# A change to a kernel

A Trainium2 kernel in Tile for eight cores. Each change is traced through the code before it is run; then its result is given, and at the end why.

## The inputs

From the reference program:

~~~python
D_MODEL = 1024
BATCH = 1
SEQ = 1024
DEPTH = 1
D_ATTN = D_MODEL // 2
HEAD_DIM_A = 64
N_HEADS_A = D_ATTN // HEAD_DIM_A
DILATED_BRANCHES = ((128, 1), (512, 4), (2048, 16))
BAND_BLOCK = 128
D_MLSTM = D_MODEL // 2
N_HEADS_M = 4
HEAD_DIM_M = D_MLSTM // N_HEADS_M
CONV_WIDTH = 4
MLSTM_CHUNK = 128
D_MIX = D_ATTN + D_MLSTM
PROJ_WIDTHS = (D_ATTN, D_ATTN, D_ATTN, D_MLSTM, D_MLSTM, D_MLSTM, N_HEADS_M, N_HEADS_M)
N_EXPERTS = 32
TOP_K = 4
D_EXPERT = D_MODEL
SWIGLU_LIMIT = 7.0
SWIGLU_ALPHA = 1.702
MOE_BLOCK = 128
DEEPNORM_ALPHA = (2 * DEPTH) ** 0.25
DEEPNORM_BETA = (8 * DEPTH) ** -0.25
LN_EPS = 1e-5
RMS_EPS = 1e-6
kernel_name = "hymba_dilated_mlstm_moe_deepnorm"
~~~

The reference program's inputs, by name, type and shape, before any split over the cores:

~~~text
x: bfloat16 [1, 1024, 1024]
w_in: bfloat16 [1, 1024, 3080]
conv_w: bfloat16 [1, 4, 512]
conv_b: bfloat16 [1, 512]
w_mq: bfloat16 [1, 4, 128, 128]
w_mk: bfloat16 [1, 4, 128, 128]
b_igate: bfloat16 [1, 4]
b_fgate: bfloat16 [1, 4]
mnorm_g: bfloat16 [1, 512]
w_out: bfloat16 [1, 1024, 1024]
ln1_g: bfloat16 [1, 1024]
ln1_b: bfloat16 [1, 1024]
w_router: bfloat16 [1, 1024, 32]
b_router: bfloat16 [1, 32]
w_gate: bfloat16 [1, 32, 1024, 1024]
b_gate: bfloat16 [1, 32, 1024]
w_up: bfloat16 [1, 32, 1024, 1024]
b_up: bfloat16 [1, 32, 1024]
w_down: bfloat16 [1, 32, 1024, 1024]
b_down: bfloat16 [1, 32, 1024]
ln2_g: bfloat16 [1, 1024]
ln2_b: bfloat16 [1, 1024]
~~~

## The kernel

This version passes the check below. Parts that the changes do not touch are left out, as marked.

~~~python
import numpy as np
import concourse.bass as bass
from concourse import mybir
BF = mybir.dt.bfloat16
F32 = mybir.dt.float32
U32 = mybir.dt.uint32
I32 = mybir.dt.int32
CAP = 256
SYNC = mybir.DependencyInfo(mybir.DependencyClass.Sync, mybir.DependencyReason.SCHED_ONLY)
ALU = mybir.AluOpType
ACT = mybir.ActivationFunctionType
AX = mybir.AxisListType
ALPHA = 2.0 ** 0.25
NEG = -1.0e30
GROUPS = [list(range(8))]
def input_shard_spec():
    ab = ("core_a", "core_b")
    abh = ("core_a", "core_b", "hbm")
    return {
        "conv_w": (None, None, ab),
        "conv_b": (None, ab),
        "w_mq": (None, ab, None, None),
# ... lines 23 to 49 left out
    perm2 = [(f == 4 * (p % 32) + r) for r in range(4)]
    perm3 = [(f == 8 * (p % 16) + b) for b in range(8)]
    own2 = (np.arange(4)[None, :] == p // 32)
    own3 = (np.arange(8)[None, :] == p // 16)
# ... lines 54 to 59 left out
DBG = {}
DBGT = {}
def kernel(tc, ins, outs):
# ... lines 63 to 67 left out
    hall = nc.dram_tensor("hall", [1280, 1024], BF)
    ypart = [nc.dram_tensor(f"ypart{i}", [1280, 512], BF) for i in range(2)]
# ... lines 70 to 72 left out
    pid = nc.partition_id()
    hd = pid // 2
    def dump(name, ap):
        if name in DBGT:
            nc.sync.dma_start(out=DBGT[name][tuple(slice(None) for _ in DBGT[name].shape)], in_=ap)
    with tc.sbuf_pool(name="wpool", bufs=4) as wpool, tc.sbuf_pool(name="keep", bufs=1) as keep:
# ... lines 79 to 82 left out
        def ps(dt=F32, shape=None):
            return psp.tile(shape or [128, 512], dt, name="ps", tag="ps")
        NM = 768
        idt = keep.tile([128, 128], BF, name="idt")
        cb = keep.tile([128, cbf_np.shape[1]], BF, name="cb")
        cf = keep.tile([128, cf_np.shape[1]], F32, name="cf")
        idb = idt[:]
# ... lines 90 to 96 left out
        ones_o = cb[:, 1024:1152]
        iota_c = cb[:, 1152:1408]
        vals = cb[:, 1408:1568].rearrange("p (r e v) -> p r e v", e=4, v=5)
        own2 = cb[:, 1568:1572]
        own3 = cb[:, 1572:1580]
        perm2 = cb[:, 1580:2092].rearrange("p (r f) -> p r f", r=4)
        perm3 = cb[:, 2092:3116].rearrange("p (r f) -> p r f", r=8)
        idf = cf[:, 0:128]
        tri_f = cf[:, 128:256]
        ones_f = cf[:, 256:384]
# ... lines 107 to 109 left out
        xo = keep.tile([128, 1024], BF, name="xo")
        g1 = keep.tile([128, 1024], BF, name="g1")
        b1 = keep.tile([128, 1024], BF, name="b1")
        g2 = keep.tile([128, 1024], BF, name="g2")
        b2 = keep.tile([128, 1024], BF, name="b2")
        brt = keep.tile([128, 32], BF, name="brt")
        cols = keep.tile([128, 128], F32, name="cols")
        hres = keep.tile([128, 1024], F32, name="hres")
        hb = keep.tile([128, 1024], BF, name="hb")
        gts = keep.tile([128, 32], F32, name="gts")
        gall = keep.tile([128, 8, 32], F32, name="gall")
        V = keep.tile([128, 8, 4, 5], BF, name="V")
        epsl = keep.tile([128, 1], F32, name="epsl")
        nc.vector.memset(epsl[:], 1e-5)
        mix = tc.sbuf_pool(name="mix", bufs=1)
        mx_ = mix.__enter__()
# ... lines 126 to 134 left out
        s2p = s2c.__enter__()
        def b2t(shape, name):
            return b2p.tile(shape, BF, name=name, tag="b2")
        def f4t(shape, name):
            return f4p.tile(shape, F32, name=name, tag="f4")
        nc.scalar.preload_act_table_set("natural_log_exp_and_others")
        nc.sync.dma_start(out=idt[:], in_=cid_d[:, :])
        rows = mx_.tile([128, 128], BF, name="rows")
        nc.gpsimd.memset(rows[:], 0.0)
        xs = b16p.tile([128, 8, 1024], BF, name="xs", tag="b16")
        xT = b16p.tile([128, 8, 1024], BF, name="xT", tag="b16")
        ws = mx_.tile([128, 8, 392], BF, name="ws")
        def wcol(c0, n, o):
            src = w_in[0, :, bass.ds(c0, n)].rearrange("(k p) c -> p k c", p=128)
            nc.sync.dma_start(out=ws[:, :, o:o + n], in_=src, allow_slow_non_contiguous=True)
        def xload(t):
            nc.sync.dma_start(out=xs[:, t, :], in_=x[0, 128 * t:128 * (t + 1), :])
# ... lines 152 to 165 left out
        big = mx_.tile([128, 2], BF, name="big")
# ... lines 167 to 172 left out
        wmqk = mx_.tile([128, 2, 128], BF, name="wmqk")
        nc.sync.dma_start(out=wmqk[:, 0, :], in_=ins["w_mq"][0, 0])
        nc.sync.dma_start(out=wmqk[:, 1, :], in_=ins["w_mk"][0, 0])
        wom = mx_.tile([128, 8, 512], BF, name="wom")
        nc.sync.dma_start(out=wom[:], in_=w_in[0, :, 2560:3072].rearrange("(k p) c -> p k c", p=128))
        nc.sync.dma_start(out=cb[:, NM:], in_=cbf_d[:, NM:])
        wr = mx_.tile([128, 8, 32], BF, name="wr")
# ... lines 180 to 182 left out
        def xpose(t):
            p = ps(BF, [128, 8, 128])
            for d in range(8):
                nc.tensor.transpose(p[:, d, :], xs[:, t, 128 * d:128 * d + 128], idb)
            (nc.vector.tensor_copy if t % 2 else nc.scalar.copy)(xT[:, :, 128 * t:128 * t + 128], p[:])
        def proj(o, n, h):
            p = ps()
            for d in range(8):
                nc.tensor.matmul(p[0:n, :], ws[:, d, o:o + n], xT[:, d, 512 * h:512 * h + 512], start=d == 0, stop=d == 7)
            return p
        xm = b2t([128, 1028], "xm")
        nc.vector.memset(xm[:, 0:4], 0.0)
        dg = mx_.tile([128, 4, 128], BF, name="dg")
# ... lines 196 to 203 left out
        g1c = cols[:, 100:108]
        b1c = cols[:, 108:116]
        qT = b2t([65, 1024], "qT")
# ... lines 207 to 209 left out
        def qkproj(h):
            p = proj(0, 128, h)
            nc.scalar.copy(qT[0:64, 512 * h:512 * h + 512], p[0:64, :])
            nc.vector.tensor_copy(kT[0:64, 512 * h:512 * h + 512], p[64:128, :])
# ... lines 214 to 226 left out
        gi = mx_.tile([128, 8], F32, name="gi")
        gf = mx_.tile([128, 8], F32, name="gf")
        bigf = mx_.tile([128, 2], F32, name="bigf")
# ... lines 230 to 232 left out
        wo = b16p.tile([128, 8, 1024], BF, name="wo", tag="b16")
        nc.sync.dma_start(out=wo[0:64], in_=ins["w_out"][0, 0:512, :].rearrange("(s p) c -> p s c", p=64))
        nc.sync.dma_start(out=wo[64:128], in_=ins["w_out"][0, 512:1024, :].rearrange("(s p) c -> p s c", p=64))
        for tl, nm in ((g1, "ln1_g"), (b1, "ln1_b"), (g2, "ln2_g"), (b2, "ln2_b")):
# ... lines 237 to 243 left out
        def load_w(i, pool):
            dmas = []
            e, nm = i // 3, ("w_gate", "w_up", "w_down")[i % 3]
            w = pool.tile([128, 8, 1024], BF, name="wt", tag="wt")
            for hf in range(2):
                dmas.append(nc.sync.dma_start(out=w[:, 4 * hf:4 * hf + 4, :],
                                              in_=ins[nm][0, e, 512 * hf:512 * hf + 512, :].rearrange("(k p) c -> p k c", p=128)))
            wts[e, nm] = w
            return dmas
        for i in range(4):
            load_w(i, wpool)
        lf = mx_.tile([128, 8], F32, name="lf")
        t1 = mx_.tile([128, 8], F32, name="t1")
        nc.vector.scalar_tensor_tensor(t1[:], gf[:], -1.0, gf[:], ALU.mult, ALU.min)
        nc.scalar.activation(t1[:], t1[:], ACT.Exp)
        nc.scalar.activation(t1[:], t1[:], ACT.Ln, bias=1.0)
        nc.vector.scalar_tensor_tensor(lf[:], gf[:], 0.0, t1[:], ALU.min, ALU.subtract)
        pG = ps(F32, [128, 8])
        nc.tensor.matmul(pG[:], tri_f, lf[:], start=True, stop=False, skip_group_check=True)
        for c in range(7):
            nc.tensor.matmul(pG[:, c + 1:8], ones_f, lf[:, c:c + 1].to_broadcast([128, 7 - c]), start=False, stop=c == 6, skip_group_check=True)
        G = mx_.tile([128, 8], F32, name="G")
        nc.vector.tensor_copy(G[:], pG[:])
        bj = mx_.tile([128, 8], F32, name="bj")
        nc.vector.tensor_tensor(bj[:], gi[:], G[:], ALU.subtract)
        mxs = mx_.tile([128, 24], BF, name="mxs")
        def s4(tl, r, b0, n):
            return tl[:, bass.ds(r + 512 * b0, n, step=4)]
        def s8(tl, b):
            return tl[:, bass.ds(b, 128, step=8)]
        def score(o, q, k, mask, first):
            nc.tensor.matmul(o, idb, mask, start=first, stop=False, skip_group_check=True)
            nc.tensor.matmul(o, q, k, start=False, stop=True, skip_group_check=True)
# ... lines 277 to 300 left out
        for g in range(2):
            p = ps(F32, [128, 4, 128])
            for i in range(4):
                b = 4 * g + i
                score(p[:, i, :], s8(qT, b), s8(kT, b), m_blk, i == 0)
            nc.vector.reduce_max(mxs[:, 16 + 4 * g:20 + 4 * g], p[:], axis=AX.X)
        xcT = b2t([128, 1024], "xcT")
        for h in range(2):
            pc = ps()
            for w in range(4):
                nc.tensor.matmul(pc[:], dg[:, w, :], xm[:, 1 + w + 512 * h:1 + w + 512 * h + 512], start=w == 0, stop=w == 3)
            nc.scalar.activation(xcT[:, 512 * h:512 * h + 512], pc[:], ACT.Silu, bias=cols[:, 120:121])
        vT = b2t([128, 1024], "vT")
        for h in range(2):
            p = proj(128, 128, h)
            (nc.scalar.copy if h else nc.vector.tensor_copy)(vT[:, 512 * h:512 * h + 512], p[:])
        xTo = b2t([128, 8, 128], "xTo")
        nc.vector.tensor_copy(xTo[:], xT[:, :, bass.ds(pid * 128, 128)])
        pm = ps(F32, [128, 4, 128])
        for g in range(4):
            for d in range(8):
                nc.tensor.matmul(pm[:, g, :], wom[:, d, 128 * g:128 * g + 128], xTo[:, d, :], start=d == 0, stop=d == 7)
        tho = s2p.tile([128, 4, 128], F32, name="tho", tag="s2")
        last_tanh = nc.scalar.activation(tho[:], pm[:], ACT.Tanh, scale=0.5)
        with tc.issue_after(last_tanh.ins):
            nc.scalar.preload_act_table_set("natural_log_exp_and_others")
        mgf = mx_.tile([128, 4], F32, name="mgf")
        nc.vector.tensor_scalar(mgf[:], cols[:, 96:100], 0.5, None, ALU.mult)
        gm = b2t([128, 8, 128], "gm")
        for g in range(4):
            for i in range(2):
                nc.gpsimd.tensor_scalar(gm[64:128, 2 * g + i, :], tho[64 * i:64 * i + 64, g, :], 1.0, mgf[64 * i:64 * i + 64, g:g + 1], ALU.add, ALU.mult)
        zer = mx_.tile([128, 1], F32, name="zer")
        nc.gpsimd.memset(zer[:], 0.0)
        Bb = mx_.tile([128, 8, 128], F32, name="Bb")
        negm = mx_.tile([64, 8, 128], F32, name="negm")
# ... lines 337 to 345 left out
        Bend = mx_.tile([128, 8], F32, name="Bend")
        nc.vector.tensor_copy(Bend[:], Bb[:, :, 127])
        wcol_ = mx_.tile([128, 8], F32, name="wcol_")
        nc.vector.tensor_tensor(wcol_[:], bj[:], Bend[:], ALU.subtract)
        dcol = mx_.tile([128, 8], F32, name="dcol")
        nc.vector.tensor_tensor(dcol[:, 1:8], Bend[:, 0:7], Bend[:, 1:8], ALU.subtract)
        Xs, Rs = [], []
        for h in range(2):
            Xh = s2p.tile([128, 4, 128], F32, name="X", tag="s2")
            Rh = s2p.tile([128, 4, 128], F32, name="R", tag="s2")
            for c in range(4):
                nc.vector.scalar_tensor_tensor(Xh[:, c, :], mTf, bj[:, 4 * h + c:4 * h + c + 1], Bb[:, 4 * h + c, :], ALU.add, ALU.subtract)
            c0 = 1 if h == 0 else 0
            nc.gpsimd.tensor_tensor(Rh[:, c0:4, :], Bend[:, 4 * h + c0 - 1:4 * h + 3].unsqueeze(2).to_broadcast([128, 4 - c0, 128]), Bb[:, 4 * h + c0:4 * h + 4, :], ALU.subtract)
            Xs.append(Xh)
            Rs.append(Rh)
        rh2 = mx_.tile([128, 8, 4], BF, name="rh2")
        nc.vector.tensor_tensor(rh2[:], mxs[:, 8:16].unsqueeze(2).to_broadcast([128, 8, 4]), own2.unsqueeze(1).to_broadcast([128, 8, 4]), ALU.mult)
        rh3 = mx_.tile([128, 8, 8], BF, name="rh3")
        nc.vector.tensor_tensor(rh3[:], mxs[:, 16:24].unsqueeze(2).to_broadcast([128, 8, 8]), own3.unsqueeze(1).to_broadcast([128, 8, 8]), ALU.mult)
        pmx = ps(F32, [128, 2, 8])
        for r in range(4):
            for b in range(2):
                nc.tensor.matmul(pmx[:, 0, 4 * b:4 * b + 4], perm2[:, r, :], rh2[:, 4 * b + r, :], start=r == 0 and b == 0, stop=r == 3, skip_group_check=True)
        for b in range(8):
            nc.tensor.matmul(pmx[:, 1, :], perm3[:, b, :], rh3[:, b, :], start=False, stop=b == 7, skip_group_check=True)
        mt = mx_.tile([128, 8], F32, name="mt")
        mtb = mx_.tile([128, 8], BF, name="mtb")
        nc.vector.tensor_tensor(mt[:], mxs[:, 0:8], pmx[:, 0, :], ALU.max)
        nc.vector.tensor_tensor(mtb[:], mt[:], pmx[:, 1, :], ALU.max)
        for h in range(2):
            p = ps()
            for b in range(4):
                nc.tensor.matmul(p[0:1, 128 * b:128 * b + 128], mtb[:, 4 * h + b:4 * h + b + 1], idb, start=b == 0, stop=b == 3, skip_group_check=True)
            (nc.scalar.copy if h else nc.vector.tensor_copy)(qT[64:65, 512 * h:512 * h + 512], p[0:1, :])
        va = mx_.tile([128, 3, 8, 128], BF, name="va")
        vm = b2t([128, 8, 128], "vm")
        nc.gpsimd.memset(va[:, :, :, 64:128], 1.0)
        nc.gpsimd.memset(vm[:, :, 64:128], 1.0)
        p1 = ps(BF, [128, 8, 128])
# ... lines 386 to 393 left out
        for b in range(8):
            nc.tensor.transpose(p2[:, 1, b, :], vT[0:64, bass.ds(b, 128, step=8)], idb[0:64, 0:64])
        nc.vector.tensor_copy(va[:, 1:3, :, 0:64], p2[:])
        qm = b2t([128, 1024], "qm")
        km = b2t([128, 1024], "km")
        kt = b2t([128, 8, 128], "kt")
        for h in range(2):
            hs = slice(512 * h, 512 * h + 512)
            p = ps()
            nc.tensor.matmul(p[:], wmqk[:, 0, :], xcT[:, hs], start=True, stop=True)
            nc.scalar.mul(qm[:, hs], p[:], 128.0 ** -0.5)
            p = ps()
            nc.tensor.matmul(p[:], wmqk[:, 1, :], xcT[:, hs], start=True, stop=True)
            nc.vector.tensor_copy(km[:, hs], p[:])
            p = ps(F32, [128, 4, 128])
            for c in range(4):
                nc.tensor.matmul(p[:, c, :], xcT[:, 512 * h + 128 * c:512 * h + 128 * c + 128], wmqk[:, 1, :], start=c == 0, stop=True, skip_group_check=True)
            nc.scalar.copy(kt[:, 4 * h:4 * h + 4, :], p[:])
        eps30 = mx_.tile([64, 1], F32, name="eps30")
        nc.vector.memset(eps30[:], 1e-30)
        po = [pop.tile([128, 512], F32, name=f"po{h}", tag="po") for h in range(2)]
        opened = [True, True]
        def pv(h, o, vt, pt):
            nc.tensor.matmul(o, vt, pt, start=opened[h], stop=False, skip_group_check=True)
            opened[h] = False
# ... lines 419 to 439 left out
        for cur, tot in groups:
# ... lines 441 to 443 left out
            pt = ptpool.tile([128, 512], BF, name="pt")
            nc.scalar.activation(pt[:, 0:tot], p[:, 0:tot], ACT.Exp, scale=0.125)
            for (kk, qq, mm, vt, outsl, n), off in cur:
                if isinstance(outsl, int):
                    for h in range(2):
                        pv(h, po[h][:, bass.ds(outsl, 64, step=8)], vt, pt[:, off + 64 * h:off + 64 * h + 64])
                else:
                    for i, (s0, stp) in enumerate(outsl):
                        pv(s0 // 512, po[s0 // 512][:, bass.ds(s0 % 512, 128, step=stp)], vt, pt[:, off + 128 * i:off + 128 * i + 128])
        nc.scalar.activation(wcol_[:], wcol_[:], ACT.Exp)
        nc.scalar.activation(dcol[:, 1:8], dcol[:, 1:8], ACT.Exp)
        vw = b2t([128, 8, 128], "vw")
        nc.gpsimd.tensor_tensor(vw[:], vm[:], wcol_[:].unsqueeze(2).to_broadcast([128, 8, 128]), ALU.mult)
        C = f4t([128, 8, 128], "C")
# ... lines 458 to 468 left out
        E = b2t([128, 8, 128], "E")
        rq = b2t([128, 8, 128], "rq")
        for h in range(2):
            c0 = 1 if h == 0 else 0
            nc.scalar.activation(E[:, 4 * h:4 * h + 4, :], Xs[h][:], ACT.Exp)
            nc.scalar.activation(rq[:, 4 * h + c0:4 * h + 4, :], Rs[h][:, c0:4, :], ACT.Exp)
        qs = b2t([128, 8, 128], "qs")
        nc.vector.tensor_tensor(qs[:, 1:8], rq[:, 1:8], qm[:].rearrange("p (c t) -> p c t", c=8)[:, 1:8], ALU.mult)
        PT = b2t([128, 8, 128], "PT")
        for h in range(2):
# ... lines 479 to 482 left out
        snd = b2t([128, 1024], "snd")
        for h in range(2):
# ... lines 485 to 491 left out
            dn = s2p.tile([64, 512], F32, name="dn", tag="s2")
# ... lines 493 to 497 left out
        for h in range(2):
            hs = slice(512 * h, 512 * h + 512)
            la = s2p.tile([64, 512], F32, name="la", tag="s2")
            nc.scalar.activation(la[:], po[h][64:128, :], ACT.Ln)
            nc.scalar.activation(la[:], la[:], ACT.Exp, scale=-1.0)
            nc.vector.tensor_tensor(snd[0:64, hs], po[h][0:64, :], la[:], ALU.mult)
        dump("snd", snd[:])
        gwr = mx_.tile([128, 8, 32], F32, name="gwr")
        bwr = s2p.tile([128, 8, 32], F32, name="bwr", tag="s2")
        nc.gpsimd.tensor_tensor(gwr[:], wr[:], g1c.unsqueeze(2).to_broadcast([128, 8, 32]), ALU.mult)
        nc.gpsimd.tensor_tensor(bwr[:], wr[:], b1c.unsqueeze(2).to_broadcast([128, 8, 32]), ALU.mult)
        pgb = ps(F32, [128, 2, 32])
        for j, w in enumerate((gwr, bwr)):
            for d in range(8):
                nc.tensor.matmul(pgb[:, j, :], ones_f, w[:, d, :], start=d == 0 and j == 0, stop=d == 7, skip_group_check=True)
        cg = mx_.tile([128, 32], F32, name="cg")
        cbr = mx_.tile([128, 32], F32, name="cbr")
        nc.vector.tensor_copy(cg[:], pgb[:, 0, :])
        nc.vector.tensor_tensor(cbr[:], pgb[:, 1, :], brt[:], ALU.add)
        rcv = b2t([128, 8, 128], "rcv")
        with tc.collective(replica_groups=GROUPS, shared_outs=[rcv[:]], sems=1) as cc:
            inc = cc.remote_dma_broadcast_einops(rcv[:], snd[:].rearrange("p (s t) -> p s t", s=8), remote_sem=cc.sems[0],
                                                 rearrange="R p S t -> S p R t")
            cc.wait_inc(cc.sems[0], inc, acquire=[rcv[:]])
        epsr = mx_.tile([128, 1], F32, name="epsr")
        nc.vector.memset(epsr[:], 1e-6)
        sq = b2t([128, 8, 128], "sq")
        nc.vector.tensor_tensor(sq[64:128], rcv[64:128], rcv[64:128], ALU.mult)
        pss = ps(F32, [128, 4, 128])
        for h in range(4):
            for i in range(2):
                nc.tensor.matmul(pss[:, h, :], ones_o[64:128, :], sq[64:128, 2 * h + i, :], start=(h == 0 and i == 0), stop=i == 1, skip_group_check=True)
        warm = ps()
        for i in range(9):
            nc.tensor.matmul(warm[:], ones_o[64:128, :], sq[64:128].rearrange("p a b -> p (a b)")[:, 0:512], start=True, stop=True, skip_group_check=True)
        rs = mx_.tile([128, 4, 128], BF, name="rs")
        rsl = s2p.tile([128, 4, 128], F32, name="rsl", tag="s2")
# ... lines 535 to 542 left out
        st1 = mx_.tile([128, 2, 6], F32, name="st1")
# ... lines 544 to 559 left out
        mv1 = mx_.tile([128, 2], F32, name="mv1")
        nc.vector.bn_aggr(mv1[:], st1[:].rearrange("p a b -> p (a b)"))
        rstd1 = mx_.tile([128, 1], F32, name="rstd1")
        nc.scalar.activation(rstd1[:], mv1[:, 1:2], ACT.Ln, bias=epsl[:])
        nc.scalar.activation(rstd1[:], rstd1[:], ACT.Exp, scale=-0.5)
        nmu = mx_.tile([128, 1], F32, name="nmu")
        nc.vector.tensor_scalar(nmu[:], mv1[:, 0:1], -1.0, None, ALU.mult)
        zg1 = hres
        nc.vector.scalar_tensor_tensor(zg1[:], z[:], mv1[:, 0:1], g1[:], ALU.subtract, ALU.mult)
        nc.vector.scalar_tensor_tensor(hb[:], zg1[:], rstd1[:], b1[:], ALU.mult, ALU.add)
        lg = mx_.tile([128, 32], F32, name="lg")
        nc.vector.scalar_tensor_tensor(lg[:], cg[:], nmu[:], pl[:], ALU.mult, ALU.add)
        nc.vector.scalar_tensor_tensor(lg[:], lg[:], rstd1[:], cbr[:], ALU.mult, ALU.add)
        v8 = mx_.tile([128, 8], F32, name="v8")
        nc.vector.max(v8[:], lg[:])
        nm = mx_.tile([128, 1], F32, name="nm")
        nc.vector.tensor_scalar(nm[:], v8[:, 0:1], -1.0, None, ALU.mult)
        ex = mx_.tile([128, 32], F32, name="ex")
        nc.scalar.activation(ex[:], lg[:], ACT.Exp, bias=nm[:])
        gsum = mx_.tile([128, 1], F32, name="gsum")
        nc.vector.scalar_tensor_tensor(gts[:], lg[:], v8[:, 3:4], ex[:], ALU.is_ge, ALU.mult, accum_out=gsum[:])
        nc.vector.reciprocal(gsum[:], gsum[:])
        nc.vector.tensor_scalar(gts[:], gts[:], gsum[:], None, ALU.mult)
        dump("gts", gts[:])
        nc.vector.scalar_tensor_tensor(hres[:], zg1[:], rstd1[:], b1[:], ALU.mult, ALU.add)
        dump("h", hres[:])
        nc.gpsimd.tensor_copy(V[:], vals)
        s2c.__exit__(None, None, None)
        ptp.__exit__(None, None, None)
# ... lines 589 to 594 left out
        with tc.sbuf_pool(name="w2", bufs=3) as w2, tc.sbuf_pool(name="moe", bufs=1) as mo, tc.sbuf_pool(name="moe2", bufs=2) as mo2, \
                tc.psum_pool(name="psg", bufs=3) as psg, tc.psum_pool(name="psd", bufs=2) as psd, tc.psum_pool(name="pst", bufs=3) as pst:
            NE = (mybir.EngineType.PE, mybir.EngineType.DVE, mybir.EngineType.Activation)
            bgf, bdf = bge, bde
            buf_ = mo.tile([128, 4, 8], F32, name="buf_")
            nc.vector.tensor_scalar(buf_[:], bue, 1.0, None, ALU.add)
            gw = mo.tile([128, 8, CAP], BF, name="gw")
            uw = mo.tile([128, 8, CAP], BF, name="uw")
            sw = mo.tile([128, 8, CAP], BF, name="sw")
            yw = mo.tile([128, 8, CAP], BF, name="yw")
            for tl in (gw, uw, sw, yw):
                nc.gpsimd.memset(tl[:], 0.0)
            xg = [mo.tile([128, 1024], BF, name=f"xg{k}") for k in range(8)]
            G4 = mo.tile([128, 8, 4], F32, name="G4")
            M4 = mo.tile([128, 8, 4], BF, name="M4")
            pos = mo.tile([128, 8, 4], F32, name="pos")
            gat = mo.tile([128, 8], F32, name="gat")
            ix = mo.tile([128, 8], U32, name="ix")
            acol = mo.tile([128, 8], F32, name="acol")
            cnt = mo.tile([1, 8], I32, name="cnt")
            def slots(S, pidx, e, h, k0):
                for r in range(8):
                    nc.tensor.matmul(pidx, S[:, r, 128 * h:128 * h + 128], V[:, r, e, :], start=(r == 0 and h == 0), stop=r == 7,
                                     skip_group_check=True)
            def index(pidx, ixo, gto, ac):
                n = pidx.shape[1]
                sx = mo2.tile([128, 2, 5], F32, name="sx")
                nc.vector.tensor_copy(sx[:, 0:n], pidx)
                nc.vector.tensor_tensor(ac, sx[:, 0:n, 4], slot_neg[:, 0:n], ALU.mult)
                nc.vector.tensor_tensor(ac, ac, sx[:, 0:n, 0], ALU.add)
                nc.vector.tensor_tensor(sx[:, 0:n, 4], sx[:, 0:n, 1], slot_hi[:, 0:n], ALU.add)
                nc.vector.tensor_tensor(ixo, ac, sx[:, 0:n, 4], ALU.add)
                nc.vector.tensor_tensor(gto, sx[:, 0:n, 2], sx[:, 0:n, 3], ALU.add)
            with tc.collective(replica_groups=GROUPS, shared_outs=[gall[:], hall[0:1024, :]], sems=2) as cc:
                i1 = cc.remote_dma_broadcast_einops(gall[:], gts[:], remote_sem=cc.sems[0], repeat="R p c -> S p R c")
                i2 = cc.remote_dma_broadcast_einops(hall[0:1024, :], hb[:], remote_sem=cc.sems[1], repeat="R p c -> S (R p) c")
                cc.wait_inc(cc.sems[0], i1, acquire=[gall[:]])
                cc.wait_inc(cc.sems[1], i2, acquire=[hall[0:1024, :]])
            nc.vector.tensor_copy(G4[:], gall[:, :, bass.ds(pid * 4, 4)])
            nc.vector.tensor_scalar(M4[:], G4[:], 0.0, None, ALU.is_gt)
            pp = pst.tile([128, 8, 4], F32, name="pp", tag="pst")
# ... lines 636 to 638 left out
            pcn = pst.tile([1, 4], F32, name="pcn", tag="pst")
# ... lines 640 to 646 left out
            def dispatch(e):
                S = mo2.tile([128, 8, CAP], BF, name="S")
                for r in range(8):
                    nc.vector.tensor_scalar(S[:, r, :], iota_c, pos[:, r, e:e + 1], None, ALU.is_equal)
                pidx = psd.tile([128, 2, 5], F32, name="pidx", tag="psd")
                for h in range(2):
                    slots(S, pidx[:, h, :], e, h, 0)
                sl = slice(2 * e, 2 * e + 2)
                index(pidx[:], ix[:, sl], gat[:, sl], acol[:, sl])
            def gather(k):
                return nc.gpsimd.indirect_dma_start(out=xg[k][:], out_offset=None, in_=hall[:, :],
                                                    in_offset=bass.IndirectOffsetOnAxis(ap=ix[:, k:k + 1], axis=0))
            def dyn(ap, rr, eng):
                return ap.shape_from_register(rr[eng]) if rr else ap
            def tr(xs_, w):
                xgT = mo2.tile([128, 8, CAP], BF, name="xgT")
                for h, xh in enumerate(xs_):
                    p = pst.tile([128, 8, 128], BF, name="pt", tag="pst")
                    for d in range(8):
                        nc.tensor.transpose(p[:, d, :], xh[:, 128 * d:128 * d + 128], idb)
                    nc.vector.tensor_copy(xgT[:, 0:4, 128 * h:128 * h + 128], p[:, 0:4])
                    nc.scalar.copy(xgT[:, 4:8, 128 * h:128 * h + 128], p[:, 4:8])
                return xgT
            def gu(e, t, xgT, W, rr):
                p = psg.tile([128, 2, CAP], F32, name="pg", tag="psg")
                for j, nm in enumerate(("w_gate", "w_up")):
                    for d in range(8):
                        nc.tensor.matmul(dyn(p[:, j, 0:W], rr, "PE"), wts[e, nm][:, d, 128 * t:128 * t + 128], dyn(xgT[:, d, 0:W], rr, "PE"),
                                         start=(j == 0 and d == 0), stop=d == 7, skip_group_check=True)
                g, u, s = gw[:, t, 0:W], uw[:, t, 0:W], sw[:, t, 0:W]
                nc.vector.tensor_scalar(dyn(g, rr, "DVE"), dyn(p[:, 0, 0:W], rr, "DVE"), bgf[:, e, t:t + 1], 7.0, ALU.add, ALU.min)
                nc.scalar.activation(dyn(s, rr, "ACT"), dyn(g, rr, "ACT"), ACT.Sigmoid, scale=1.702)
                nc.vector.tensor_scalar(dyn(u, rr, "DVE"), dyn(p[:, 1, 0:W], rr, "DVE"), buf_[:, e, t:t + 1], 8.0, ALU.add, ALU.min)
                nc.vector.scalar_tensor_tensor(u, u, -6.0, g, ALU.max, ALU.mult)
                nc.vector.tensor_tensor(s, s, u, ALU.mult)
            def dn(e, dt, W, rr):
                p = psd.tile([128, 512], F32, name="pd", tag="psd")
                for t in range(8):
                    nc.tensor.matmul(dyn(p[:, 0:W], rr, "PE"), wts[e, "w_down"][:, t, 128 * dt:128 * dt + 128], dyn(sw[:, t, 0:W], rr, "PE"),
                                     start=t == 0, stop=t == 7)
                nc.scalar.activation(dyn(yw[:, dt, 0:W], rr, "ACT"), dyn(p[:, 0:W], rr, "ACT"), ACT.Identity, bias=bdf[:, e, dt:dt + 1])
            def fin(e, c, blocks):
                prev = None
                for h, gcol, icol, ye in blocks:
                    p = pst.tile([128, 4, 128], BF, name="pf", tag="pst")
                    for d in range(4):
                        nc.tensor.transpose(p[:, d, :], yw[:, 4 * c + d, 128 * h:128 * h + 128], idb)
                    o = ye[:, 512 * c:512 * c + 512]
                    if h == 0:
                        nc.vector.tensor_scalar(o, p[:].rearrange("p a b -> p (a b)"), gcol, None, ALU.mult)
                    else:
                        nc.scalar.mul(o, p[:].rearrange("p a b -> p (a b)"), gcol)
                    sc = nc.gpsimd.indirect_dma_start(out=ypart[c][:, :], out_offset=bass.IndirectOffsetOnAxis(ap=icol, axis=0),
                                                      in_=o, in_offset=None, compute_op=ALU.add)
                    if prev is not None:
                        tc.declare_no_dep(sc.ins, prev.ins, reason="the two blocks of an expert hold different rows")
                    prev = sc
            def blocks(e):
                return [(h, gat[:, 2 * e + h:2 * e + h + 1], ix[:, 2 * e + h:2 * e + h + 1], xg[2 * e + h]) for h in range(2)]
            dispatch(0)
            dispatch(1)
            ixf = mo.tile([128, 1], U32, name="ixf")
            gatf = mo.tile([128, 1], F32, name="gatf")
            acf = mo.tile([128, 1], F32, name="acf")
            nmax = nc.values_load(cnt[:, 4:5], min_val=0, max_val=1024, skip_runtime_bounds_check_because="a count of the 1024 tokens")
            with tc.If(nmax > CAP):
                keep_w = dict(wts)
                for e in range(4):
                    for i in range(3):
                        load_w(3 * e + i, w2)
                    for b in range(CAP // 128, 8):
                        S = mo2.tile([128, 8, CAP], BF, name="S")
                        for r in range(8):
                            nc.vector.tensor_scalar(S[:, r, 0:128], iota_c[:, 0:128], 128.0 * b, pos[:, r, e:e + 1], ALU.add, ALU.is_equal)
                        pidx = psd.tile([128, 1, 5], F32, name="pidx", tag="psd")
                        slots(S, pidx[:, 0, :], e, 0, 0)
                        index(pidx[:], ixf[:], gatf[:], acf[:])
                        nc.gpsimd.indirect_dma_start(out=xg[0][:], out_offset=None, in_=hall[:, :],
                                                     in_offset=bass.IndirectOffsetOnAxis(ap=ixf[:], axis=0))
                        xt = tr(xg[0:1], 128)
                        for t in range(8):
                            gu(e, t, xt, 128, None)
                        for dt in range(8):
                            dn(e, dt, 128, None)
                        for c in range(2):
                            fin(e, c, [(0, gatf[:], ixf[:], xg[0])])
# ... lines 733 to 739 left out
            for i in range(4, 7):
                for dma in load_w(i, w2):
                    tc.add_manual_dep(dma.ins, last_gather.ins.name, SYNC, reason="the gathers go first")
# ... lines 743 to 765 left out
            rsum_ = w2.tile([128, 2, 8, 512], BF, name="rsum", tag="wt")
            oall_ = w2.tile([128, 2, 8, 512], BF, name="oall", tag="wt")
# ... lines 768 to 780 left out
            st = mo.tile([128, 2, 6], F32, name="st")
            for c in range(2):
                p = psg.tile([128, 512], F32, name="pz", tag="psg")
# ... lines 784 to 787 left out
            mv = mo.tile([128, 2], F32, name="mv")
            nc.vector.bn_aggr(mv[:], st[:].rearrange("p a b -> p (a b)"))
            rstd = mo.tile([128, 1], F32, name="rstd")
# ... lines 791 to 793 left out
            ob = [mo.tile([128, 512], BF, name=f"ob{c}") for c in range(2)]
# ... lines 795 to 806 left out
~~~

## The check

Each version is built for the chip and then run in the instruction-level simulator with its race detector on. The run must end, and the outputs must be finite and agree with the reference within bounds. A version can fail by a data race, a semaphore race, a deadlock, NaN or inf, wrong values, a read of memory that it has not written, or a refusal by the build. The simulator fills memory that was never written with NaN and refuses most reads of bytes that still belong to an earlier tile. Tile gives a tile its slot at its first write; tiles of one tag take their slots in the order in which the code first writes them, while other ready work may be reordered; a deadlock over slots is found when the kernel is built. The race detector takes semaphore waits and drains, with what follows from them, as order. Queue order serves between TensorE's matmuls and transposes, except in the row-tile case below; on another engine it does not order a compute instruction's write after an earlier compute instruction's read, whatever the distance. It also counts as data races, when nothing orders them, two engines on one PSUM bank and 32-partition quadrant, reads included; two matmuls from different row tiles of one tiling mode into one bank and quadrant; and two Pool instructions in which different Q7 cores both read or both write the same 16 partitions, the cores being counted from each operand's start partition. A wait on an engine's compute instruction covers its earlier compute instructions. Most reads of SBUF or PSUM bytes last written under another tensor's name are refused, padding included.

## Change 1, to the kernel above

~~~diff
--- before.py
+++ after.py
@@ -252,6 +252,8 @@
             return dmas
         for i in range(4):
             load_w(i, wpool)
+        zer = mx_.tile([128, 1], F32, name="zer")
+        nc.gpsimd.memset(zer[:], 0.0)
         lf = mx_.tile([128, 8], F32, name="lf")
         t1 = mx_.tile([128, 8], F32, name="t1")
         nc.vector.scalar_tensor_tensor(t1[:], gf[:], -1.0, gf[:], ALU.mult, ALU.min)
@@ -260,8 +262,10 @@
         nc.vector.scalar_tensor_tensor(lf[:], gf[:], 0.0, t1[:], ALU.min, ALU.subtract)
         pG = ps(F32, [128, 8])
         nc.tensor.matmul(pG[:], tri_f, lf[:], start=True, stop=False, skip_group_check=True)
-        for c in range(7):
-            nc.tensor.matmul(pG[:, c + 1:8], ones_f, lf[:, c:c + 1].to_broadcast([128, 7 - c]), start=False, stop=c == 6, skip_group_check=True)
+        lfp = mx_.tile([128, 8], F32, name="lfp")
+        nc.vector.memset(lfp[:, 0:1], 0.0)
+        nc.vector.tensor_tensor_scan(lfp[:, 1:8], lf[:, 0:7], zer[:].to_broadcast([128, 7]), 0.0, ALU.add, ALU.add)
+        nc.tensor.matmul(pG[:], ones_f, lfp[:], start=False, stop=True, skip_group_check=True)
         G = mx_.tile([128, 8], F32, name="G")
         nc.vector.tensor_copy(G[:], pG[:])
         bj = mx_.tile([128, 8], F32, name="bj")
@@ -304,34 +308,37 @@
                 b = 4 * g + i
                 score(p[:, i, :], s8(qT, b), s8(kT, b), m_blk, i == 0)
             nc.vector.reduce_max(mxs[:, 16 + 4 * g:20 + 4 * g], p[:], axis=AX.X)
+        rh2 = mx_.tile([128, 8, 4], BF, name="rh2")
+        nc.vector.tensor_tensor(rh2[:], mxs[:, 8:16].unsqueeze(2).to_broadcast([128, 8, 4]), own2.unsqueeze(1).to_broadcast([128, 8, 4]), ALU.mult)
+        rh3 = mx_.tile([128, 8, 8], BF, name="rh3")
+        nc.vector.tensor_tensor(rh3[:], mxs[:, 16:24].unsqueeze(2).to_broadcast([128, 8, 8]), own3.unsqueeze(1).to_broadcast([128, 8, 8]), ALU.mult)
+        pmx = ps(F32, [128, 2, 8])
+        for r in range(4):
+            for b in range(2):
+                nc.tensor.matmul(pmx[:, 0, 4 * b:4 * b + 4], perm2[:, r, :], rh2[:, 4 * b + r, :], start=r == 0 and b == 0, stop=r == 3, skip_group_check=True)
+        for b in range(8):
+            nc.tensor.matmul(pmx[:, 1, :], perm3[:, b, :], rh3[:, b, :], start=False, stop=b == 7, skip_group_check=True)
+        mt = mx_.tile([128, 8], F32, name="mt")
+        mtb = mx_.tile([128, 8], BF, name="mtb")
+        nc.vector.tensor_tensor(mt[:], mxs[:, 0:8], pmx[:, 0, :], ALU.max)
+        nc.vector.tensor_tensor(mtb[:], mt[:], pmx[:, 1, :], ALU.max)
+        for h in range(2):
+            p = ps()
+            for b in range(4):
+                nc.tensor.matmul(p[0:1, 128 * b:128 * b + 128], mtb[:, 4 * h + b:4 * h + b + 1], idb, start=b == 0, stop=b == 3, skip_group_check=True)
+            (nc.scalar.copy if h else nc.vector.tensor_copy)(qT[64:65, 512 * h:512 * h + 512], p[0:1, :])
         xcT = b2t([128, 1024], "xcT")
         for h in range(2):
             pc = ps()
             for w in range(4):
                 nc.tensor.matmul(pc[:], dg[:, w, :], xm[:, 1 + w + 512 * h:1 + w + 512 * h + 512], start=w == 0, stop=w == 3)
-            nc.scalar.activation(xcT[:, 512 * h:512 * h + 512], pc[:], ACT.Silu, bias=cols[:, 120:121])
+            last_silu = nc.scalar.activation(xcT[:, 512 * h:512 * h + 512], pc[:], ACT.Silu, bias=cols[:, 120:121])
+        with tc.issue_after(last_silu.ins):
+            nc.scalar.preload_act_table_set("natural_log_exp_and_others")
         vT = b2t([128, 1024], "vT")
         for h in range(2):
             p = proj(128, 128, h)
             (nc.scalar.copy if h else nc.vector.tensor_copy)(vT[:, 512 * h:512 * h + 512], p[:])
-        xTo = b2t([128, 8, 128], "xTo")
-        nc.vector.tensor_copy(xTo[:], xT[:, :, bass.ds(pid * 128, 128)])
-        pm = ps(F32, [128, 4, 128])
-        for g in range(4):
-            for d in range(8):
-                nc.tensor.matmul(pm[:, g, :], wom[:, d, 128 * g:128 * g + 128], xTo[:, d, :], start=d == 0, stop=d == 7)
-        tho = s2p.tile([128, 4, 128], F32, name="tho", tag="s2")
-        last_tanh = nc.scalar.activation(tho[:], pm[:], ACT.Tanh, scale=0.5)
-        with tc.issue_after(last_tanh.ins):
-            nc.scalar.preload_act_table_set("natural_log_exp_and_others")
-        mgf = mx_.tile([128, 4], F32, name="mgf")
-        nc.vector.tensor_scalar(mgf[:], cols[:, 96:100], 0.5, None, ALU.mult)
-        gm = b2t([128, 8, 128], "gm")
-        for g in range(4):
-            for i in range(2):
-                nc.gpsimd.tensor_scalar(gm[64:128, 2 * g + i, :], tho[64 * i:64 * i + 64, g, :], 1.0, mgf[64 * i:64 * i + 64, g:g + 1], ALU.add, ALU.mult)
-        zer = mx_.tile([128, 1], F32, name="zer")
-        nc.gpsimd.memset(zer[:], 0.0)
         Bb = mx_.tile([128, 8, 128], F32, name="Bb")
         negm = mx_.tile([64, 8, 128], F32, name="negm")
         for h in range(2):
@@ -359,25 +366,6 @@
             nc.gpsimd.tensor_tensor(Rh[:, c0:4, :], Bend[:, 4 * h + c0 - 1:4 * h + 3].unsqueeze(2).to_broadcast([128, 4 - c0, 128]), Bb[:, 4 * h + c0:4 * h + 4, :], ALU.subtract)
             Xs.append(Xh)
             Rs.append(Rh)
-        rh2 = mx_.tile([128, 8, 4], BF, name="rh2")
-        nc.vector.tensor_tensor(rh2[:], mxs[:, 8:16].unsqueeze(2).to_broadcast([128, 8, 4]), own2.unsqueeze(1).to_broadcast([128, 8, 4]), ALU.mult)
-        rh3 = mx_.tile([128, 8, 8], BF, name="rh3")
-        nc.vector.tensor_tensor(rh3[:], mxs[:, 16:24].unsqueeze(2).to_broadcast([128, 8, 8]), own3.unsqueeze(1).to_broadcast([128, 8, 8]), ALU.mult)
-        pmx = ps(F32, [128, 2, 8])
-        for r in range(4):
-            for b in range(2):
-                nc.tensor.matmul(pmx[:, 0, 4 * b:4 * b + 4], perm2[:, r, :], rh2[:, 4 * b + r, :], start=r == 0 and b == 0, stop=r == 3, skip_group_check=True)
-        for b in range(8):
-            nc.tensor.matmul(pmx[:, 1, :], perm3[:, b, :], rh3[:, b, :], start=False, stop=b == 7, skip_group_check=True)
-        mt = mx_.tile([128, 8], F32, name="mt")
-        mtb = mx_.tile([128, 8], BF, name="mtb")
-        nc.vector.tensor_tensor(mt[:], mxs[:, 0:8], pmx[:, 0, :], ALU.max)
-        nc.vector.tensor_tensor(mtb[:], mt[:], pmx[:, 1, :], ALU.max)
-        for h in range(2):
-            p = ps()
-            for b in range(4):
-                nc.tensor.matmul(p[0:1, 128 * b:128 * b + 128], mtb[:, 4 * h + b:4 * h + b + 1], idb, start=b == 0, stop=b == 3, skip_group_check=True)
-            (nc.scalar.copy if h else nc.vector.tensor_copy)(qT[64:65, 512 * h:512 * h + 512], p[0:1, :])
         va = mx_.tile([128, 3, 8, 128], BF, name="va")
         vm = b2t([128, 8, 128], "vm")
         nc.gpsimd.memset(va[:, :, :, 64:128], 1.0)
@@ -394,21 +382,6 @@
         for b in range(8):
             nc.tensor.transpose(p2[:, 1, b, :], vT[0:64, bass.ds(b, 128, step=8)], idb[0:64, 0:64])
         nc.vector.tensor_copy(va[:, 1:3, :, 0:64], p2[:])
-        qm = b2t([128, 1024], "qm")
-        km = b2t([128, 1024], "km")
-        kt = b2t([128, 8, 128], "kt")
-        for h in range(2):
-            hs = slice(512 * h, 512 * h + 512)
-            p = ps()
-            nc.tensor.matmul(p[:], wmqk[:, 0, :], xcT[:, hs], start=True, stop=True)
-            nc.scalar.mul(qm[:, hs], p[:], 128.0 ** -0.5)
-            p = ps()
-            nc.tensor.matmul(p[:], wmqk[:, 1, :], xcT[:, hs], start=True, stop=True)
-            nc.vector.tensor_copy(km[:, hs], p[:])
-            p = ps(F32, [128, 4, 128])
-            for c in range(4):
-                nc.tensor.matmul(p[:, c, :], xcT[:, 512 * h + 128 * c:512 * h + 128 * c + 128], wmqk[:, 1, :], start=c == 0, stop=True, skip_group_check=True)
-            nc.scalar.copy(kt[:, 4 * h:4 * h + 4, :], p[:])
         eps30 = mx_.tile([64, 1], F32, name="eps30")
         nc.vector.memset(eps30[:], 1e-30)
         po = [pop.tile([128, 512], F32, name=f"po{h}", tag="po") for h in range(2)]
@@ -450,6 +423,21 @@
                 else:
                     for i, (s0, stp) in enumerate(outsl):
                         pv(s0 // 512, po[s0 // 512][:, bass.ds(s0 % 512, 128, step=stp)], vt, pt[:, off + 128 * i:off + 128 * i + 128])
+        qm = b2t([128, 1024], "qm")
+        km = b2t([128, 1024], "km")
+        kt = b2t([128, 8, 128], "kt")
+        for h in range(2):
+            hs = slice(512 * h, 512 * h + 512)
+            p = ps()
+            nc.tensor.matmul(p[:], wmqk[:, 0, :], xcT[:, hs], start=True, stop=True)
+            nc.scalar.mul(qm[:, hs], p[:], 128.0 ** -0.5)
+            p = ps()
+            nc.tensor.matmul(p[:], wmqk[:, 1, :], xcT[:, hs], start=True, stop=True)
+            nc.vector.tensor_copy(km[:, hs], p[:])
+            p = ps(F32, [128, 4, 128])
+            for c in range(4):
+                nc.tensor.matmul(p[:, c, :], xcT[:, 512 * h + 128 * c:512 * h + 128 * c + 128], wmqk[:, 1, :], start=c == 0, stop=True, skip_group_check=True)
+            nc.scalar.copy(kt[:, 4 * h:4 * h + 4, :], p[:])
         nc.scalar.activation(wcol_[:], wcol_[:], ACT.Exp)
         nc.scalar.activation(dcol[:, 1:8], dcol[:, 1:8], ACT.Exp)
         vw = b2t([128, 8, 128], "vw")
@@ -474,6 +462,20 @@
             nc.scalar.activation(rq[:, 4 * h + c0:4 * h + 4, :], Rs[h][:, c0:4, :], ACT.Exp)
         qs = b2t([128, 8, 128], "qs")
         nc.vector.tensor_tensor(qs[:, 1:8], rq[:, 1:8], qm[:].rearrange("p (c t) -> p c t", c=8)[:, 1:8], ALU.mult)
+        xTo = b2t([128, 8, 128], "xTo")
+        nc.vector.tensor_copy(xTo[:], xT[:, :, bass.ds(pid * 128, 128)])
+        pm = ps(F32, [128, 4, 128])
+        for g in range(4):
+            for d in range(8):
+                nc.tensor.matmul(pm[:, g, :], wom[:, d, 128 * g:128 * g + 128], xTo[:, d, :], start=d == 0, stop=d == 7)
+        tho = s2p.tile([128, 4, 128], F32, name="tho", tag="s2")
+        nc.scalar.activation(tho[:], pm[:], ACT.Exp, scale=-1.0)
+        nc.scalar.activation(tho[:], tho[:], ACT.Ln, bias=1.0)
+        nc.scalar.activation(tho[:], tho[:], ACT.Exp, scale=-1.0)
+        gm = b2t([128, 8, 128], "gm")
+        for g in range(4):
+            for i in range(2):
+                nc.gpsimd.tensor_scalar(gm[64:128, 2 * g + i, :], tho[64 * i:64 * i + 64, g, :], cols[64 * i:64 * i + 64, 96 + g:97 + g], None, ALU.mult)
         PT = b2t([128, 8, 128], "PT")
         for h in range(2):
             p = ps(F32, [128, 4, 128])
@@ -502,23 +504,25 @@
             nc.scalar.activation(la[:], la[:], ACT.Exp, scale=-1.0)
             nc.vector.tensor_tensor(snd[0:64, hs], po[h][0:64, :], la[:], ALU.mult)
         dump("snd", snd[:])
-        gwr = mx_.tile([128, 8, 32], F32, name="gwr")
-        bwr = s2p.tile([128, 8, 32], F32, name="bwr", tag="s2")
-        nc.gpsimd.tensor_tensor(gwr[:], wr[:], g1c.unsqueeze(2).to_broadcast([128, 8, 32]), ALU.mult)
-        nc.gpsimd.tensor_tensor(bwr[:], wr[:], b1c.unsqueeze(2).to_broadcast([128, 8, 32]), ALU.mult)
-        pgb = ps(F32, [128, 2, 32])
-        for j, w in enumerate((gwr, bwr)):
-            for d in range(8):
-                nc.tensor.matmul(pgb[:, j, :], ones_f, w[:, d, :], start=d == 0 and j == 0, stop=d == 7, skip_group_check=True)
-        cg = mx_.tile([128, 32], F32, name="cg")
-        cbr = mx_.tile([128, 32], F32, name="cbr")
-        nc.vector.tensor_copy(cg[:], pgb[:, 0, :])
-        nc.vector.tensor_tensor(cbr[:], pgb[:, 1, :], brt[:], ALU.add)
+        warm = ps()
+        for i in range(5):
+            nc.tensor.matmul(warm[:], idb, snd[:, 0:512], start=True, stop=True, skip_group_check=True)
         rcv = b2t([128, 8, 128], "rcv")
         with tc.collective(replica_groups=GROUPS, shared_outs=[rcv[:]], sems=1) as cc:
             inc = cc.remote_dma_broadcast_einops(rcv[:], snd[:].rearrange("p (s t) -> p s t", s=8), remote_sem=cc.sems[0],
                                                  rearrange="R p S t -> S p R t")
             cc.wait_inc(cc.sems[0], inc, acquire=[rcv[:]])
+        gb_wr = s2p.tile([128, 8, 64], F32, name="gb_wr", tag="s2")
+        gwr = gb_wr[:, :, 0:32]
+        nc.gpsimd.tensor_tensor(gwr, wr[:], g1c.unsqueeze(2).to_broadcast([128, 8, 32]), ALU.mult)
+        nc.gpsimd.tensor_tensor(gb_wr[:, :, 32:64], wr[:], b1c.unsqueeze(2).to_broadcast([128, 8, 32]), ALU.mult)
+        pgb = ps(F32, [128, 64])
+        for d in range(8):
+            nc.tensor.matmul(pgb[:], ones_f, gb_wr[:, d, :], start=d == 0, stop=d == 7)
+        cg = mx_.tile([128, 32], F32, name="cg")
+        cbr = mx_.tile([128, 32], F32, name="cbr")
+        nc.vector.tensor_copy(cg[:], pgb[:, 0:32])
+        nc.vector.tensor_tensor(cbr[:], pgb[:, 32:64], brt[:], ALU.add)
         epsr = mx_.tile([128, 1], F32, name="epsr")
         nc.vector.memset(epsr[:], 1e-6)
         sq = b2t([128, 8, 128], "sq")
@@ -527,9 +531,8 @@
         for h in range(4):
             for i in range(2):
                 nc.tensor.matmul(pss[:, h, :], ones_o[64:128, :], sq[64:128, 2 * h + i, :], start=(h == 0 and i == 0), stop=i == 1, skip_group_check=True)
-        warm = ps()
-        for i in range(9):
-            nc.tensor.matmul(warm[:], ones_o[64:128, :], sq[64:128].rearrange("p a b -> p (a b)")[:, 0:512], start=True, stop=True, skip_group_check=True)
+        for i in range(5):
+            nc.tensor.matmul(warm[:], idb, rcv[:, 0:4, :], start=True, stop=True, skip_group_check=True)
         rs = mx_.tile([128, 4, 128], BF, name="rs")
         rsl = s2p.tile([128, 4, 128], F32, name="rsl", tag="s2")
         nc.scalar.activation(rsl[64:128], pss[64:128], ACT.Ln, bias=epsr[64:128])
@@ -566,10 +569,12 @@
         nc.vector.tensor_scalar(nmu[:], mv1[:, 0:1], -1.0, None, ALU.mult)
         zg1 = hres
         nc.vector.scalar_tensor_tensor(zg1[:], z[:], mv1[:, 0:1], g1[:], ALU.subtract, ALU.mult)
-        nc.vector.scalar_tensor_tensor(hb[:], zg1[:], rstd1[:], b1[:], ALU.mult, ALU.add)
         lg = mx_.tile([128, 32], F32, name="lg")
         nc.vector.scalar_tensor_tensor(lg[:], cg[:], nmu[:], pl[:], ALU.mult, ALU.add)
         nc.vector.scalar_tensor_tensor(lg[:], lg[:], rstd1[:], cbr[:], ALU.mult, ALU.add)
+        for h in range(2):
+            hs = slice(512 * h, 512 * h + 512)
+            nc.vector.scalar_tensor_tensor(hb[:, hs], zg1[:, hs], rstd1[:], b1[:, hs], ALU.mult, ALU.add)
         v8 = mx_.tile([128, 8], F32, name="v8")
         nc.vector.max(v8[:], lg[:])
         nm = mx_.tile([128, 1], F32, name="nm")
@@ -579,9 +584,10 @@
         gsum = mx_.tile([128, 1], F32, name="gsum")
         nc.vector.scalar_tensor_tensor(gts[:], lg[:], v8[:, 3:4], ex[:], ALU.is_ge, ALU.mult, accum_out=gsum[:])
         nc.vector.reciprocal(gsum[:], gsum[:])
-        nc.vector.tensor_scalar(gts[:], gts[:], gsum[:], None, ALU.mult)
+        last_g = nc.vector.tensor_scalar(gts[:], gts[:], gsum[:], None, ALU.mult)
+        with tc.issue_after(last_g.ins):
+            nc.vector.scalar_tensor_tensor(hres[:], zg1[:], rstd1[:], b1[:], ALU.mult, ALU.add)
         dump("gts", gts[:])
-        nc.vector.scalar_tensor_tensor(hres[:], zg1[:], rstd1[:], b1[:], ALU.mult, ALU.add)
         dump("h", hres[:])
         nc.gpsimd.tensor_copy(V[:], vals)
         s2c.__exit__(None, None, None)
@@ -602,7 +608,9 @@
             uw = mo.tile([128, 8, CAP], BF, name="uw")
             sw = mo.tile([128, 8, CAP], BF, name="sw")
             yw = mo.tile([128, 8, CAP], BF, name="yw")
-            for tl in (gw, uw, sw, yw):
+            for tl in (gw, uw):
+                nc.vector.memset(tl[:], 0.0)
+            for tl in (sw, yw):
                 nc.gpsimd.memset(tl[:], 0.0)
             xg = [mo.tile([128, 1024], BF, name=f"xg{k}") for k in range(8)]
             G4 = mo.tile([128, 8, 4], F32, name="G4")
@@ -715,21 +723,22 @@
                     for i in range(3):
                         load_w(3 * e + i, w2)
                     for b in range(CAP // 128, 8):
+                        xf = xg[(b + 3 * e) % 8]
                         S = mo2.tile([128, 8, CAP], BF, name="S")
                         for r in range(8):
                             nc.vector.tensor_scalar(S[:, r, 0:128], iota_c[:, 0:128], 128.0 * b, pos[:, r, e:e + 1], ALU.add, ALU.is_equal)
                         pidx = psd.tile([128, 1, 5], F32, name="pidx", tag="psd")
                         slots(S, pidx[:, 0, :], e, 0, 0)
                         index(pidx[:], ixf[:], gatf[:], acf[:])
-                        nc.gpsimd.indirect_dma_start(out=xg[0][:], out_offset=None, in_=hall[:, :],
+                        nc.gpsimd.indirect_dma_start(out=xf[:], out_offset=None, in_=hall[:, :],
                                                      in_offset=bass.IndirectOffsetOnAxis(ap=ixf[:], axis=0))
-                        xt = tr(xg[0:1], 128)
+                        xt = tr([xf], 128)
                         for t in range(8):
                             gu(e, t, xt, 128, None)
                         for dt in range(8):
                             dn(e, dt, 128, None)
                         for c in range(2):
-                            fin(e, c, [(0, gatf[:], ixf[:], xg[0])])
+                            fin(e, c, [(0, gatf[:], ixf[:], xf)])
                 wts.update(keep_w)
             for k in range(4):
                 gather(k)
~~~

### Trace

1. The hunks, in order.
- h1: `zer` (mx_, [128,1] F32) and its Pool memset move up.
- h2: seven `pG` matmuls become one over a new `lfp` [128,8] F32, built by a scan.
- h3: the `rh2`/`rh3`/`pmx`/`mt`/`mtb` block and the writes of `qT[64:65]` move before `xcT`; a table preload follows `last_silu`; `xTo`, `pm`, `tho`, `gm` leave; `mgf` goes.
- h4, h5: the old copy of the max block and `qm`/`km`/`kt` leave.
- h6: `qm`/`km`/`kt` (tag b2) return after the `groups` loop.
- h7: `xTo`, `pm`, `tho` (tag s2) and `gm` return after `qs`, with Exp/Ln/Exp for Tanh.
- h8: `warm` moves before the collective; `gwr`/`bwr` become `gb_wr` [128,8,64] in s2 after it; `pgb` becomes [128,64].
- h9: five `warm` matmuls read `rcv`.
- h10: `hb` goes in halves after `lg`.
- h11: the `hres` write goes under `issue_after`.
- h12: `gw`, `uw` are memset on Vector.
- h13: the overflow path rotates through `xg[(b + 3*e) % 8]`.

2. Does the scan give the same prefix? It writes `lfp[:, 1:8]` from `lf[:, 0:7]`, initial 0.0, add then add `zer`. Column 1 is lf0, column 4 is lf0+lf1+lf2+lf3, column 7 is lf0 to lf6. Column 0 is set by `nc.vector.memset(lfp[:, 0:1], 0.0)`. The old loop added lf[c] to columns c+1 to 7, so column 4 got lf0 to lf3 as well. Equal. Both scan inputs start at partition 0 in SBUF, so the quadrant hang does not arise. `zer` is written by Pool earlier in the code. In PSUM, `tri_f` opens all eight columns with start=True and the second matmul adds to the same eight.

3. Is the moved max block fed? `mxs[:, 16:24]` is finished by the loop just above it. `mxs[:, 0:16]` is written in left-out lines that precede that loop in both versions. `own2`, `own3`, `perm2`, `perm3` are slices of `cb`, loaded before. For `pmx`, start=True occurs only at r=0, b=0; the other columns find their bits clear and overwrite, then r=1 to 3 add. The `perm3` matmuls use start=False on columns 8 to 15: b=0 overwrites, b=7 ends. Unchanged.

4. `score` reads the whole of `qT` (65 rows) through `s8(qT, b)`. Does the write of row 64 now get ahead of a max-pass score? The last of those scores, g=1, i=3, is printed before the block, and Tile makes the write wait on earlier readers. The score uses in the `groups` loop come later, as before. Closed by that order.

5. Activation tables. The preload sits behind `last_silu` on ScalarE, and Silu is the last printed function outside the exp/ln set before the MoE part. The Trainium skill, in "ScalarE: Activation LUTs", says that a back-end pass normally puts a load before each activation needing one, so the preload only shifts time.

6. The new gate: exp(-x), ln(1+·), exp(-·) gives 1/(1+e^-x), the sigmoid. The old one was (tanh(x/2)+1)·0.5·g, which is sigmoid·g. The scalar is now `cols[64 * i:64 * i + 64, 96 + g:97 + g]`, where `mgf` held 0.5 times the same element. Could e^-x be inf? That needs x below about -88, not expected of a 1024-term projection of this sort. Output partitions 64:128, input 64i: the same geometry as before. `tho` is SBUF, so Pool may read it.

7. Pool cores. For i=1, core 0 reads `cols` partitions 64-79, while the `gb_wr` products read `cols` there with core 4. Do they touch the same bytes? The gate reads columns 96 to 99, g1c reads 100 to 107, b1c 108 to 115. The bytes are disjoint. `gm` writes for i=0 and i=1 go to different indices 2g+i, both from core 0. No common bytes.

8. b2 slots (the count is left out). Live by the old code at `kt`: qT, kT, xcT, gm, vm, qm, km, kt. In the new code qT and kT have had their last read in the `groups` loop before `qm` is first written, and gm does not exist yet, so the need is smaller. At `xTo`: vm, qm, km, E, qs, xTo, plus whatever state copy is hidden; `rq` was last read by `qs`. `gm` depends on `pm`, after which `xTo` is finished. At `PT` the set is that of the old code: gm is live there in both. No tile waits on a later reader that the old order lacked.

9. s2 slots. Order is now X0, R0, X1, R1, tho, dn.., la, la, gb_wr, rsl. `tho` is written after the Exp reads of all X and R, so it can take any of their slots. Its readers, the `gm` products, precede `dn`. `gb_wr` is 8·64·4 = 2048 bytes, equal to X. Was only `bwr` in s2 before, while `gwr` lived in mx_? Yes, so `gwr` now stays live through its hidden reader in lines 544 to 559, beside `rsl`. The old code kept four s2 tiles live (Xs and Rs of both halves), so at least four slots exist; two are known to be in use here. A hidden reader indexing `gwr[:, d, :]` works on the slice too. How many s2 tiles the hidden lines add cannot be seen.

10. `xT` stays live until `xTo`. `wo`, the only later printed b16 tile, is first written before both old and new places, so no printed b16 tile now waits on `xTo`. `wom` is in mx_ and is not reused.

11. `warm`: first written before `pgb` and `pss`, last written after them. Three ps tiles live at once; the slot count is left out, but `po` takes two banks of eight, leaving room for six. `snd[:, 0:512]` needs both halves: rows 64:128 by the left-out lines for h=0, as the remote send also needs, rows 0:64 by the printed multiply. The second batch reads `rcv[:, 0:4, :]` after `cc.wait_inc(... acquire=[rcv[:]])`; all 128 partitions of `rcv` are sent. Its moving operand has 4·128 = 512 elements against `warm[:]` of 512 columns, one bank. Would the builder object to a 3-D operand against a 2-D output? An access pattern of that kind is legal for hardware; the builder's check is unseen. The batch reads BF16 on both sides, and nothing reads `warm`.

12. `pgb`: one matmul per d writes 64 columns, start at d=0, stop at d=7. Columns 0:32 are the g products, 32:64 the b products, and `cg`, `cbr` read those slices. Equal to the old sums.

13. `hb` in halves: columns 0:512 and 512:1024, same operands. `hres` is the same tile as `zg1`; its overwrite follows the reads by `hb` in code, so Tile still tracks that write after read. `issue_after` only adds an edge from `last_g`, which does not depend on `hres` being rewritten, so no cycle. `lg` reads `pl`, `cg`, `nmu`, not `hb`.

14. Memsets of `gw`, `uw` on Vector: SBUF targets, tracked. The overflow path: e=0 uses xg 2 to 7, e=1 uses 5, 6, 7, 0, 1, 2, e=3 starts at 11 mod 8 = 3. Each trip gathers into `xf`, transposes it, then `fin` overwrites and scatters it: one buffer used consistently. `gather(k)` after the block rewrites each tile with tracked waits.

15. Weighing. No printed line gives a fault. The riskiest new access is `warm` reading `rcv[:, 0:4, :]`, closed by the `wait_inc` with `acquire=[rcv[:]]`, with its operand rank the remaining doubt. Next is `gwr` living in an s2 slot through hidden lines, where too few slots would show as a build deadlock. The forecast is that the version passes.

Verdict before the run: it passes the check (chance of passing: 77 in 100).

### Result

The version passed the check.

## Why change 1 passed

A near version deadlocked:

~~~text
concourse.bass_interp.DeadlockException: Deadlock detected!
Tile tho_847 (needed by I-848, InstActivation from kernel.py::448) is waiting for a slot of tag 's2' of pool 's2' (bufs=4); all of that tag's slots are held by R_614, R_621, X_613, X_620.
Tile wt_9256 (needed by I-9257, InstDMACopy from kernel.py::249) is waiting for a slot of tag 'wt' (without tag= or offset=, a tile's tag is its name) of pool 'wpool' (bufs=4); all of that tag's slots are held by wt_411, wt_414, wt_417, wt_420.
If the tiles on a line above must be live at the same time, raise bufs= for their tag or give some of them another tag.
[cut]
~~~

From that version to this one:

~~~diff
--- before.py
+++ after.py
@@ -439,4 +439,28 @@
                 nc.tensor.matmul(p[:, c, :], xcT[:, 512 * h + 128 * c:512 * h + 128 * c + 128], wmqk[:, 1, :], start=c == 0, stop=True, skip_group_check=True)
             nc.scalar.copy(kt[:, 4 * h:4 * h + 4, :], p[:])
+        nc.scalar.activation(wcol_[:], wcol_[:], ACT.Exp)
+        nc.scalar.activation(dcol[:, 1:8], dcol[:, 1:8], ACT.Exp)
+        vw = b2t([128, 8, 128], "vw")
+        nc.gpsimd.tensor_tensor(vw[:], vm[:], wcol_[:].unsqueeze(2).to_broadcast([128, 8, 128]), ALU.mult)
+        C = f4t([128, 8, 128], "C")
+        Cb = b2t([128, 8, 128], "Cb")
+        for h in range(2):
+            p = ps(F32, [128, 4, 128])
+            for c in range(4 * h, min(7, 4 * h + 4)):
+                nc.tensor.matmul(p[:, c % 4, :], kt[:, c, :], vw[:, c, :], start=c % 4 == 0, stop=True, skip_group_check=True)
+            for c in range(4 * h, min(7, 4 * h + 4)):
+                if c == 0:
+                    nc.vector.tensor_copy(C[:, 1, :], p[:, 0, :])
+                else:
+                    nc.vector.scalar_tensor_tensor(C[:, c + 1, :], C[:, c, :], dcol[:, c:c + 1], p[:, c % 4, :], ALU.mult, ALU.add)
+        nc.gpsimd.tensor_copy(Cb[:, 1:8], C[:, 1:8])
+        E = b2t([128, 8, 128], "E")
+        rq = b2t([128, 8, 128], "rq")
+        for h in range(2):
+            c0 = 1 if h == 0 else 0
+            nc.scalar.activation(E[:, 4 * h:4 * h + 4, :], Xs[h][:], ACT.Exp)
+            nc.scalar.activation(rq[:, 4 * h + c0:4 * h + 4, :], Rs[h][:, c0:4, :], ACT.Exp)
+        qs = b2t([128, 8, 128], "qs")
+        nc.vector.tensor_tensor(qs[:, 1:8], rq[:, 1:8], qm[:].rearrange("p (c t) -> p c t", c=8)[:, 1:8], ALU.mult)
         xTo = b2t([128, 8, 128], "xTo")
         nc.vector.tensor_copy(xTo[:], xT[:, :, bass.ds(pid * 128, 128)])
@@ -453,28 +477,4 @@
             for i in range(2):
                 nc.gpsimd.tensor_scalar(gm[64:128, 2 * g + i, :], tho[64 * i:64 * i + 64, g, :], cols[64 * i:64 * i + 64, 96 + g:97 + g], None, ALU.mult)
-        nc.scalar.activation(wcol_[:], wcol_[:], ACT.Exp)
-        nc.scalar.activation(dcol[:, 1:8], dcol[:, 1:8], ACT.Exp)
-        vw = b2t([128, 8, 128], "vw")
-        nc.gpsimd.tensor_tensor(vw[:], vm[:], wcol_[:].unsqueeze(2).to_broadcast([128, 8, 128]), ALU.mult)
-        C = f4t([128, 8, 128], "C")
-        Cb = b2t([128, 8, 128], "Cb")
-        for h in range(2):
-            p = ps(F32, [128, 4, 128])
-            for c in range(4 * h, min(7, 4 * h + 4)):
-                nc.tensor.matmul(p[:, c % 4, :], kt[:, c, :], vw[:, c, :], start=c % 4 == 0, stop=True, skip_group_check=True)
-            for c in range(4 * h, min(7, 4 * h + 4)):
-                if c == 0:
-                    nc.vector.tensor_copy(C[:, 1, :], p[:, 0, :])
-                else:
-                    nc.vector.scalar_tensor_tensor(C[:, c + 1, :], C[:, c, :], dcol[:, c:c + 1], p[:, c % 4, :], ALU.mult, ALU.add)
-        nc.gpsimd.tensor_copy(Cb[:, 1:8], C[:, 1:8])
-        E = b2t([128, 8, 128], "E")
-        rq = b2t([128, 8, 128], "rq")
-        for h in range(2):
-            c0 = 1 if h == 0 else 0
-            nc.scalar.activation(E[:, 4 * h:4 * h + 4, :], Xs[h][:], ACT.Exp)
-            nc.scalar.activation(rq[:, 4 * h + c0:4 * h + 4, :], Rs[h][:, c0:4, :], ACT.Exp)
-        qs = b2t([128, 8, 128], "qs")
-        nc.vector.tensor_tensor(qs[:, 1:8], rq[:, 1:8], qm[:].rearrange("p (c t) -> p c t", c=8)[:, 1:8], ALU.mult)
         PT = b2t([128, 8, 128], "PT")
         for h in range(2):
~~~

The place most likely to break was tag `s2`, which the message gives as `bufs=4`. `Xs` and `Rs` fill all four slots with X0, R0, X1 and R1, and they are freed only by the Exp activations that write `E` and `rq`. In this version `tho = s2p.tile(...)` is first written by `nc.scalar.activation(tho[:], pm[:], ACT.Exp, scale=-1.0)`, which stands after those activations. The four slots can then be released without `tho`.

The near version put the `tho` block ahead of the `E`/`rq` loop. Its message says `tho_847` waits for a slot of tag 's2' held by `R_614, R_621, X_613, X_620`. The releases needed `E` and `rq`, tiles of tag b2 first written later in the code than `gm`, a tile of the same tag whose writes read `tho`. Neither could proceed. The line on `wt_9256` is likely a consequence, since the four held `wt` tiles are used only in the MoE part.

The deciding rule is the slot rule in the check's text: a tile takes its slot at first write, and tiles of a tag are written in code order. The message confirms the count of four. Before the change, `tho` was written before any X or R and read by the `gm` products at once, so it gave its slot back in time.

On a chip. No chip run of this version is shown, and a pass in the simulator leaves that open.

The trace in hindsight. The forecast was right. Step 9 decided it: "`tho` is written after the Exp reads of all X and R, so it can take any of their slots", and its "at least four slots exist" matches `bufs=4`. The last step ranks `rcv` first and mentions `s2` only for `gwr`, so the real risk was closed but underrated.

Step 7 counts the cores rightly: at i=1 the operand from `cols` starts at partition 64, so core 0 reads 64-79, while core 4 reads them for the `gb_wr` products, and both `gm` writes of one `g` start at partition 64. It takes disjoint columns as enough, while the check's text speaks of partitions. The pass shows that the detector reported no race there, but not whether the columns or an order between the instructions is the reason.

Steps 3, 8, 9 and 11 leaned on left-out lines. The pass settles the `warm` operand rank and the slots for `gb_wr`.

To carry over. When a block that first writes a tile of a shared tag is moved, count the tag's live tiles there and, if they fill its slots, check that the last reader of at least one of them is printed before the new first write.
